# A change to a kernel

A Trainium2 kernel in raw Bass. Each change is traced through the code before it is run; then its result is given, and at the end why.

## The inputs

From the reference program:

~~~python
D_MODEL = 1024
BATCH = 1
SEQ = 256
DEPTH = 1
MIX_W = D_MODEL
HEAD_DIM = 64
ATTN_W = MIX_W // 2
N_ATTN_HEADS = ATTN_W // HEAD_DIM
N_KV_HEADS = 2
KV_W = N_KV_HEADS * HEAD_DIM
WINDOW = 128
BLOCK = 128
RET_W = MIX_W - ATTN_W
N_RET_HEADS = 4
RET_HEAD_DIM = RET_W // N_RET_HEADS
RET_CHUNK = 128
IN_W = ATTN_W + 2 * KV_W + 4 * RET_W
D_FF = 2816
CONV_WIDTH = 3
RMS_EPS = 1e-6
GN_EPS = 1e-6
MASK_VALUE = -1e30
CHUNK = 64
N_HEADS_A = 4
HEAD_DIM_A = 64
WIDTH_A = N_HEADS_A * 2 * HEAD_DIM_A
Q_BLOCK = 128
N_HEADS_B = 8
HEAD_DIM_B = 64
WIDTH_B = N_HEADS_B * HEAD_DIM_B
N_PREV_CHUNKS = 8
REL_CLIP = 128
IN_COLS = 3 * WIDTH_A + 3 * WIDTH_B + 2 * D_MODEL
N_EXPERTS = 32
TOP_K = 4
D_FF_2 = 1024
SWIGLU_ALPHA = 1.702
SWIGLU_LIMIT = 7.0
EXPERT_BLOCK = 128
DEEPNORM_ALPHA = (2 * DEPTH) ** 0.25
DEEPNORM_BETA = (8 * DEPTH) ** -0.25
LN_EPS = 1e-5
_drawn_inputs = setup_inputs
def setup_inputs(seed=0):
    out = dict(first_inputs(seed))
    for name, value in second_inputs(seed + 1).items():
        if name != "x":
            out[name + "_2"] = value
    return out
def setup_inputs(seed=0):
    import zlib
    import numpy as np
    out = dict(_drawn_inputs(seed))
    spreads = {}
    factors = {'mix_post_norm': 2.766,
     'ffn_pre_norm': 2.836,
     'conv_b': 5.997,
     'ffn_post_norm': 4.146,
     'b_gate_2': 8.0,
     'lambda_q1_2': 8.0,
     'lambda_k1_2': 8.0,
     'lambda_q2_2': 64.0,
     'lambda_k2_2': 52.688,
     'subln_w_2': 7.486,
     'rel_bias_2': 8.0,
     'w_branch_b_2': 2.949,
     'ln1_b_2': 2.677,
     'b_router_2': 19.418,
     'b_exp_in_2': 26.366,
     'b_exp_out_2': 8.0,
     'ln2_b_2': 2.85}
    for name, (base, spread) in spreads.items():
        noise = np.random.default_rng([zlib.crc32(name.encode()), seed]).standard_normal(out[name].shape)
        drawn = base * np.exp(spread * noise) if base else spread * noise
        out[name] = __import__('jax').numpy.asarray(drawn.astype(out[name].dtype))
    for name, factor in factors.items():
        out[name] = (out[name] * factor).astype(out[name].dtype)
    return out
~~~

## The kernel

This version passes the check below. Parts that the changes do not touch are left out, as marked.

~~~python
from contextlib import ExitStack
import numpy as np
import concourse.bass as bass
from concourse import mybir
F32 = mybir.dt.float32
BF16 = mybir.dt.bfloat16
I32 = mybir.dt.int32
U32 = mybir.dt.uint32
F32R = mybir.dt.float32r
ALU = mybir.AluOpType
ACT = mybir.ActivationFunctionType
AX = mybir.AxisListType
P = 128
D = 1024
SEQ = 256
T = SEQ // P
KD = D // P
HEAD = 64
RET_HEADS, RET_DIM = 4, 128
F_UP = 2816
NF = F_UP // P
E = 32
FE = 1024
XS = 32
# ... lines 25 to 32 left out
HALF = 512
KEYS = P + 2 * P
NEG = -1e30
RMS_EPS, GN_EPS, LN_EPS = 1e-6, 1e-6, 1e-5
ALPHA = 2.0 ** 0.25
LAM_INIT = 0.8 - 0.6
ALIBI_HEADS, BAND_HEADS = 4, 8
# ... lines 40 to 42 left out
IDENT, AEYE, FLIP, TRI, ONES, IOTA, OWN, EXPI, RANKS = 0, 128, 256, 384, 512, 640, 736, 769, 801
STAY = 833
MASK1, DECAY, ROTQ, ROTK = 0, KEYS, KEYS + 4 * KEYS, KEYS + 4 * KEYS + 512
TAB1 = KEYS + 4 * KEYS + 1024
TAP0, TAP1, PRE1, PRE2, BGATE, TAP2, CBIAS = 0, 44, 88, 96, 104, 120, 164
NCOL = 208
def tables():
    i, j = np.arange(P)[:, None], np.arange(P)[None, :]
    stay = np.zeros((P, STAY), np.float32)
# ... lines 52 to 69 left out
        at = DECAY + h * KEYS
# ... lines 71 to 78 left out
        for at, s in ((ROTQ, 1.0), (ROTK, RET_DIM ** -0.5)):
            t1[:, at + 256 * t:at + 256 * t + P] = s * np.cos(turn)
            t1[:, at + 256 * t + P:at + 256 * t + 256] = s * sign * np.sin(turn)
    alibi = np.zeros((P, ALIBI_HEADS, KEYS), np.float32)
# ... lines 83 to 87 left out
    return {"tab_stay": stay, "tab_mix1": t1, "tab_alibi": alibi}
EVENTS = """
x_in tab_stay_in tab1_in cols_in small_in router_in tab2_in rows_in rows_out toep_in toep_ps toep_ready ln12_in bias_in
# ... lines 91 to 101 stand in the diff
h1_ready final_ready out_done
own_ready picks_ready gather_ps xT_ready order_ready
gu_part gu_early g_ready u_ready gu_ready sig_ready a_ready aT_ps aT_ready source_ready back_ps back_ready y_part y_early y_ready combined
""".split()
def program(nc, ins, out):
    x_dram = ins["x"].rearrange("b (t p) d -> p (b t) d", p=P)
    out_dram = out.rearrange("b (t p) d -> p (b t) d", p=P)
    with ExitStack() as ctx:
# ... lines 110 to 113 left out
        FF_PLACE = 2048
        M2_PLACE = 20224
        W2 = 3
# ... lines 117 to 124 stand in the diff
        big_mem = ctx.enter_context(nc.sbuf_tensor("big_mem", [P, KD * 2 * FE + KD * D], F32))
        late = ctx.enter_context(nc.sbuf_tensor("late", [P, T * D], F32))
# ... lines 127 to 143 left out
        cols8 = [v.rearrange("p (k n) -> p k n", k=KD) for v in slot]
        rows4 = [v.rearrange("p (k n) -> p k n", k=4) for v in slot]
# ... lines 146 to 156 stand in the diff
            ("gateT", (16, SEQ)), ("oD", (T, HALF)), ("oaT", (4, SEQ)), ("obT", (4, SEQ)),
            ("junk", (T, P)), ("alibi", (ALIBI_HEADS, KEYS)), ("toep", (BAND_HEADS, SEQ))])
        assert sum(int(np.prod(v.shape[1:])) for v in m2.values()) <= M2_PLACE
        m2["tmp"] = m2["score"][:, 0, 0:2 * SEQ].rearrange("p (a n) -> p a n", a=2)
        at = sum(int(np.prod(m2[n].shape[1:])) for n in ("score", "turned", "qaT", "kaT", "va", "qbT", "kbT", "vb", "gateT"))
        toep_flipped = big_mem[:, at:at + BAND_HEADS * SEQ].rearrange("p (h k) -> p h k", h=BAND_HEADS)
# ... lines 163 to 167 left out
        hT_lo, = splits(("hT_lo", F32R, KD, SEQ))
        hT = sb("hT", KD, SEQ)
        mergedT = late[:].rearrange("p (k n) -> p k n", k=KD)
        h1 = late[:].rearrange("p (t d) -> p t d", t=T)
# ... lines 172 to 175 left out
        bc = sb("bc", 4, D)
        stay = sb("stay", STAY)
        stage = sb("stage", 2, P)
        cols = sb("cols", NCOL)
# ... lines 180 to 185 left out
        stat = sb("stat", 64)
        bn = sb("bn", 32)
# ... lines 188 to 194 left out
        gate = sb("gate", T, E + 1)
# ... lines 196 to 207 left out
        ident = stay[:, IDENT:IDENT + P]
# ... lines 209 to 211 left out
        ps = ctx.enter_context(nc.psum_tensor("ps", [P, 8, 512], F32))
        block = ctx.enter_context(nc.Block())
        def both(banks):
            return ps[:, banks:banks + 2, :].rearrange("p a b -> p (a b)")
        UP = 8
        def uses(n):
            return len([i for i in range(n % 3, n + 1, 3) if i != UP])
# ... lines 219 to 231 stand in the diff
            eng.wait_ge(s[f"slot{n % 3}_in"], 16 * uses(n))
        def w_cols(name, c0, n):
# ... lines 234 to 241 left out
        def _(sp):
            def load(n, src):
# ... lines 244 to 246 left out
                dst = kind[n % 3][:, :src.shape[1], :src.shape[2]]
# ... lines 248 to 277 left out
            with sp.Fori(1, NF // 2) as j:
                for u in range(2):
                    for g in range(2):
                        sp.wait_ge(s[f"lo{2 * u + g}"], j)
                        load_up(j, u, g)
            for c in range(6):
                if 9 + c == UP + 3:
                    sp.wait_ge(s["lo2"], NF // 2)
                load(9 + c, w_rows("w_down", 4 * c, min(4, NF - 4 * c)))
# ... lines 287 to 293 stand in the diff
            load(26, w_rows("w_branch_b_2", 0, 4))
            for n in range(2):
# ... lines 296 to 302 left out
            for part in range(3):
                sp.dma_start(moe["bias"][E * part:E * (part + 1), 0:2 * FE], ins["b_exp_in_2"][0]).then_inc(s["bias_in"], 16)
            sp.dma_start(moe["bias"][0:E, 2 * FE:], ins["b_exp_out_2"][0]).then_inc(s["bias_in"], 16)
            sp.wait_ge(s["counts_ready"], 1)
            done = sp.alloc_register("sp_done")
            sp.reg_mov(done, 0)
            sp.wait_ge(s["order_ready"], 1)
            with sp.Fori(1, E) as e:
                before = sp.value_load(order[0:1, bass.ds(e - 1, 1)], min_val=0, max_val=E - 1)
# ... lines 312 to 327 left out
        def _(pool):
            pool.wait_ge(s["rows_in"], 16)
            nc.gpsimd.tensor_copy(rows[0:BAND_HEADS, 0:PAD], rows[0:BAND_HEADS, PAD:PAD + 1].broadcast_to([BAND_HEADS, PAD])).then_inc(s["rows_ready"], 1)
# ... lines 331 to 337 stand in the diff
            nc.gpsimd.memset(moe["bias"], 0.0).then_inc(s["bias_zeroed"], 1)
            nc.gpsimd.memset(moe["gateT"], 0.0).then_inc(s["gateT_zeroed"], 1)
        @block.tensor
# ... lines 341 to 348 stand in the diff
                    for t in range(T):
                        last = nc.tensor.transpose(ps[:, k // 2, 256 * (k % 2) + P * t:256 * (k % 2) + P * (t + 1)],
                                                   src[:, t, P * k:P * (k + 1)], ident)
                    if k % 2:
# ... lines 353 to 358 stand in the diff
                for c in range(4):
# ... lines 360 to 364 left out
            def proj_tok(n, bank, waits):
# ... lines 366 to 466 left out
            for r in range(2):
                b = 4 + 2 * r
                pe.wait_ge(s["pv_out"], 3 + r)
                for m in range(2):
                    hd = 2 * r + m
# ... lines 472 to 474 left out
            for r in range(2):
                b = 4 + 2 * r
                pe.wait_ge(s["decay_ready"], r + 1)
                for m in range(2):
                    hd = 2 * r + m
                    v = [m1["vr"][:, t, P * hd:P * (hd + 1)] for t in range(T)]
                    w = m1["inner"][:, hd, :]
                    mm(ps[:, b, P * m:P * (m + 1)], w[:, 0:P], v[0], start=True, stop=True)
# ... lines 483 to 511 stand in the diff
                    for g in range(2):
# ... lines 513 to 547 stand in the diff
            def split_tok(n, bank, waits):
                pe.wait_ge(s["proj_act"], waits)
                for i in range(4):
                    p = 4 * (n - 15) + i
                    pe.wait_ge(s["m2_lo"], p + 1)
                    for z in range(2):
                        k = 2 * i + z
                        for t in range(T):
                            tok = slice(P * t, P * (t + 1))
                            mm(ps[:, bank + t, :], hT2_hi[:, k, tok], split_piece(w2_hi, p)[:, z, :], start=(k == 0), stop=False)
# ... lines 558 to 568 stand in the diff
            split_T(18, 2, 17)
# ... lines 570 to 606 left out
            for n in range(2):
                landed(pe, 27 + n)
                for t in range(T):
# ... lines 610 to 612 left out
                    if n == 1:
# ... lines 614 to 620 stand in the diff
                    last = mm(ps[:, 4, E * t:E * (t + 1)], hT[:, k, P * t:P * (t + 1)], router[:, k, :], start=(k == 0), stop=(k == KD - 1))
# ... lines 622 to 652 left out
            def gu(blocks, landed_all, tokens_all):
                def each(at, m, stationary, weights, start, stop):
                    w = D * m // P
                    bank = 4 + at // XS
# ... lines 657 to 676 left out
            def turn_a(at, m):
                w = D * m // P
                for c in range(w // P):
                    place = ps[:, 5, P * c:P * (c + 1)] if m > XS else ps[:, 4 + at // XS, SEQ + P * c:SEQ + P * (c + 1)]
# ... lines 681 to 783 left out
        def _(act):
            run = nc.scalar.activation
# ... lines 786 to 788 left out
            act.dma_start(stay[:], ins["tab_stay"]).then_inc(s["tab_stay_in"], 16)
            nc.scalar.preload_act_table(ACT.Sqrt)
            roots = [0]
            def root(place):
                roots[0] += 1
                act.wait_ge(s["square_ready"], roots[0])
                run(place, place, ACT.Sqrt).then_inc(s["root_ready"], 1)
            def norm_roots():
                for t in range(T):
                    root(bn[:, 16 * t + 13:16 * t + 14])
            def squares(src, n):
                for t in range(T):
# ... lines 801 to 814 stand in the diff
            def exps(u):
# ... lines 816 to 869 left out
            for t in range(T):
                act.wait_ge(s["proj_ps"], 10 + t)
                run(m1["gate"][:, t, :], ps[:, t, :], ACT.Silu).then_inc(s["proj_act"], 1)
            attend(4, 0, 4)
            copied(12, m1["qrT"].rearrange("p a b -> p (a b)"), both(2))
            attend(5, 0, 4)
# ... lines 876 to 904 stand in the diff
                for g in range(2):
                    f = 2 * j + u + NF * g
# ... lines 907 to 909 left out
            def gelu(j, u):
                act.wait_ge(s[f"conv{u}"], j + 2)
                run(ff["gelu"][:, u, :], ff["conv"][:, u, 0, :], ACT.Gelu_apprx_tanh).then_inc(s[f"gelu{u}"], 1)
            def y_high(j, u):
                act.wait_ge(s[f"y{u}"], j + 2)
                run(y_hi[:, bass.ds(2 * j + u, 1), :].rearrange("p a b -> p (a b)"), ff["y"][:, u, :], ACT.Copy).then_inc(s[f"y{u}_hi"], 1)
            def high_down(k):
                b = k % 4
                if b == 0:
                    landed(act, 9 + k // 4)
                act.wait_ge(s[f"step{b}"], NF // 2 + k // 4)
                run(w_hi[:, b, :], rows4[(9 + k // 4) % 3][:, b, :], ACT.Copy).then_inc(s[f"hi{b}"], 1)
# ... lines 922 to 932 left out
            nc.scalar.preload_act_table(ACT.Gelu_apprx_tanh)
# ... lines 934 to 965 stand in the diff
                high(p + 3)
                if n >= 17:
                    exps(n - 13)
                if n not in BY_ROWS:
                    act.wait_ge(s["m2_step"], p + 2)
                    copy(0, ps[:, bank, :]).then_inc(s["proj_act"], 1)
                high(p + 4)
                high(p + 5)
                act.wait_ge(s["m2_step"], p + 4)
                if n in BY_ROWS:
                    copy(0, ps[:, bank, :]).then_inc(s["proj_act"], 1)
                copy(1, ps[:, bank + 1, :]).then_inc(s["proj_act"], 1)
# ... lines 978 to 1008 left out
            for i in range(2):
                for g in range(2):
                    c = KD * g + 4 * i
                    v = m2["gateT"][:, c:c + 4, :].rearrange("p a b -> p (a b)")
# ... lines 1013 to 1019 stand in the diff
                run(gate[:, t, 0:E], lg[:, t, :], ACT.Exp, bias=ssum[:, t:t + 1]).then_inc(s["own_act"], 1)
            act.wait_ge(s["gateT_zeroed"], 1)
            act.wait_ge(s["gateT_ps"], 1)
            run(moe["gateT"][0:E, :], ps[0:E, 6, 0:SEQ], ACT.Copy).then_inc(s["gateT_ready"], 1)
            def part(name, at, m):
                return moe[name][:, KD * at:KD * at + D * m // P]
            def sigmoid(index, at, m):
                act.wait_ge(s["g_ready"], index + 1)
                run(part("sig", at, m), part("g", at, m), ACT.Sigmoid, scale=1.702).then_inc(s["sig_ready"], 1)
            def tokens_in(lo, hi, n):
                act.wait_ge(s["gather_ps"], n)
                run(moe["xT"][:, lo:hi, :].rearrange("p k m -> p (k m)"), ps[:, 7, 0:(hi - lo) * SLOTS], ACT.Copy).then_inc(s["xT_ready"], 1)
# ... lines 1032 to 1082 left out
        def _(dve):
            v = nc.vector
            chain = ctx.enter_context(nc.semaphore("dve_chain"))
            links, powers = [0], [0]
            def link(ins_):
# ... lines 1088 to 1094 stand in the diff
                    if scale is None:
# ... lines 1096 to 1110 stand in the diff
                dve.wait_ge(s["root_ready"], powers[0])
                link(v.reciprocal(dst, dst))
            def rms_h(n, sq):
                dve.wait_ge(s["sq_done"], sq)
                r = stat[:, 2 * n:2 * n + 2]
                power(r, r, 1.0 / D, RMS_EPS)
                for t in range(T):
                    last = v.tensor_scalar(h[:, t, :], x[:, t, :], stat[:, 2 * n + t:2 * n + t + 1], None, ALU.mult)
                last.then_inc(s["h_ready"], 1)
            def squared(place, scale, eps):
                powers[0] += 1
                v.tensor_scalar(place, place, scale, eps, ALU.mult, ALU.add).then_inc(s["square_ready"], 1)
                return powers[0]
# ... lines 1124 to 1141 stand in the diff
                    st = bn[:, 16 * t:16 * t + 12].rearrange("p (a c) -> p a c", a=2)
                    for a in range(2):
                        last = v.bn_stats(st[:, a, :], src(t)[:, HALF * a:HALF * (a + 1)])
                    link(last)
                    link(v.bn_aggr(mv[t], bn[:, 16 * t:16 * t + 12]))
                    taken[t] = squared(mv[t][:, 1:2], 1.0, LN_EPS)
                def scaled(t, place):
                    inverted(mv[t][:, 1:2], taken[t])
# ... lines 1150 to 1163 stand in the diff
                    if t and between is not None:
                        shifted(0, place).then_inc(ready, 1)
                    moments(t)
                    scaled(t, place)
                    if t or between is None:
                        shifted(t, place).then_inc(ready, 1)
            def softmax(u):
# ... lines 1171 to 1178 left out
                else:
                    hd = 2 * (u - 8)
                    v.scalar_tensor_tensor(sc[:, :, 0:P], raw[:, :, 0:P], HEAD ** -0.5, m2["toep"][:, hd:hd + 2, P:SEQ], ALU.mult, ALU.add)
                    link(v.scalar_tensor_tensor(sc[:, :, P:KEYS], raw[:, :, P:KEYS], HEAD ** -0.5, m2["toep"][:, hd:hd + 2, :], ALU.mult, ALU.add))
# ... lines 1183 to 1224 left out
            v.tensor_copy(m1["kva"], both(2)[:, 0:3 * SEQ]).then_inc(s["kva_ready"], 1)
            dve.wait_ge(s["tab1_in"], 16)
            dve.wait_ge(s["small_in"], 16 * 11)
            def rotate(raw, rot, at, need):
                dve.wait_ge(s["proj_act"], need)
                for t in range(T):
                    pair = lambda b: b[:, t, :].rearrange("p (h d z) -> p h d z", h=RET_HEADS, z=2)
# ... lines 1232 to 1237 left out
                        last = v.tensor_tensor(pair(m1["swap"])[:, :, :, z], pair(raw)[:, :, :, 1 - z],
                                               sin[:, :, z].unsqueeze(1).broadcast_to([P, RET_HEADS, RET_DIM // 2]), ALU.mult)
                    link(last)
                    last = v.tensor_tensor(rot[:, t, :], rot[:, t, :], m1["swap"][:, t, :], ALU.add)
# ... lines 1242 to 1252 left out
                v.tensor_tensor(m1["inner"][:, 2 * r:2 * r + 2, :], ps[:, b:b + 2, 0:KEYS], dec[:, 2 * r:2 * r + 2, :], ALU.mult).then_inc(s["decay_ready"], 1)
            dve.wait_ge(s["proj_act"], 10)
            mvs, taken = [stat[:, 16 + 8 * r:24 + 8 * r] for r in range(2)], []
# ... lines 1256 to 1265 left out
            for r in range(2):
                b, mv = 4 + 2 * r, mvs[r]
                inverted(mv[:, 1:8:2], taken[r])
                for i in range(4):
                    t, m = i // 2, i % 2
                    last = v.tensor_scalar(m1["ret"][:, t, P * (2 * r + m):P * (2 * r + m + 1)], ps[:, b, P * i:P * (i + 1)],
                                           mv[:, 2 * i:2 * i + 1], mv[:, 2 * i + 1:2 * i + 2], ALU.subtract, ALU.mult)
# ... lines 1273 to 1285 stand in the diff
                dve.sem_inc(s[f"y{u}_lo"], 1)
            fchain = ctx.enter_context(nc.semaphore("first_tap"))
            def low_down(k):
                b = k % 4
                dve.wait_ge(s[f"hi{b}"], NF // 2 + k // 4 + 1)
                v.tensor_tensor(w_lo[:, b, :], rows4[(9 + k // 4) % 3][:, b, :], w_hi[:, b, :].bitcast(F32), ALU.subtract).then_inc(s[f"lo{b}"], 1)
# ... lines 1292 to 1306 left out
            def y_low(j, u):
                place = lambda parts: parts[:, bass.ds(2 * j + u, 1), :].rearrange("p a b -> p (a b)")
                dve.wait_ge(s[f"y{u}_hi"], j + 1)
                v.tensor_tensor(place(y_lo), ff["y"][:, u, :], place(y_hi).bitcast(F32), ALU.subtract).then_inc(s[f"y{u}_lo"], 1)
            def dve_up(j, split_next):
# ... lines 1312 to 1317 left out
                taps(j, 1)
# ... lines 1319 to 1335 stand in the diff
            last.then_inc(s["own_dve"], 1)
            v.tensor_scalar(subw[:], subw[:], 1.0 - LAM_INIT, None, ALU.mult)
# ... lines 1338 to 1340 left out
            dve.wait_ge(s["tab2_in"], 16)
            dve.wait_ge(s["toep_ready"], 1)
# ... lines 1343 to 1347 left out
            for m in range(KD):
# ... lines 1349 to 1352 left out
                v.tensor_tensor(mergedT[:, m, :], mergedT[:, m, :], m2["tmp"][:, m % 2, :], ALU.add).then_inc(s["merged_ready"], 1)
            dve.wait_ge(s["ln12_in"], 64)
            def mixed_in(t):
# ... lines 1356 to 1362 stand in the diff
                    r = slice(E, 2 * E) if n == 0 else slice(2 * E, 3 * E)
# ... lines 1364 to 1366 left out
                    v.tensor_tensor(rest, rest, bias_parts[r, :], ALU.subtract).then_inc(s["bias_split"], 1)
# ... lines 1368 to 1425 left out
            def swiglu(index, at, m):
                w = D * m // P
                g, u, sig, a = (moe[z][:, KD * at:KD * at + w] for z in ("g", "u", "sig", "a"))
                bank = 4 + at // XS
# ... lines 1430 to 1528 left out
    arrays, ins = {}, {}
# ... lines 1530 to 1532 left out
        ins[name] = nc.dram_tensor("in_" + name, a.shape, F32, kind="ExternalInput").ap()
# ... lines 1534 to 1537 left out
~~~

## The check

Each version is built for the chip and then run in the instruction-level simulator with its race detector on. The run must end, and the outputs must be finite and agree with the reference within bounds. A version can fail by a data race, a semaphore race, a deadlock, NaN or inf, wrong values, a read of memory that it has not written, or a refusal by the build. The simulator fills memory that was never written with NaN and refuses most reads of bytes that still belong to an earlier tile.

## Change 1, to the kernel above

~~~diff
--- before.py
+++ after.py
@@ -91,11 +91,12 @@
 slot0_in slot1_in slot2_in up0_in up1_in
 own_act own_dve square_ready root_ready
 sq_done h_ready cols_ps cols_ready hT_ps hT_act hT_dve
+h_tile tile_ps tile_hi ffn_ps
 proj_ps proj_act kva_ready
 scores_ps biased exps_done probs_ready turn_ps turn_ev pv_ps pv_out
 rot_ready inner_ps decay_ready ret_ps ret_ready
 mixed_ps post_ready
-hi0 hi1 hi2 hi3 lo0 lo1 lo2 lo3 step0 step1 step2 step3 hT_hi hT_lo y0_hi y1_hi y0_lo y1_lo m2_hi m2_lo m2_step oD_ready
+hi0 hi1 hi2 hi3 lo0 lo1 lo2 lo3 step0 step1 step2 step3 hT_lo y0_hi y1_hi y0_lo y1_lo m2_hi m2_lo m2_step oD_ready
 aff0 aff1 conv0 conv1 gelu0 gelu1 y0 y1
 slot_used gates_ready branch_ps merged_ready out_ps
 rows_ready logits_ps sel_ready gates_done gateT_ps gateT_ready rank_ps counts_ready bias_zeroed bias_split gateT_zeroed
@@ -117,8 +118,8 @@
         def splits(*places):
             with ExitStack() as early:
                 return [early.enter_context(nc.sbuf_tensor(name, [P, *shape], dt)) for name, dt, *shape in places]
-        y_hi, y_lo, _, hT_hi, w_hi, w_lo = splits(
-            ("y_hi", F32R, NF, SEQ), ("y_lo", F32R, NF, SEQ), ("ff_place", F32, FF_PLACE),
+        y_hi, y_lo, early_piece, hT_hi, w_hi, w_lo = splits(
+            ("y_hi", F32R, NF, SEQ), ("y_lo", F32R, NF, SEQ), ("early_piece", F32R, 2, FF_PLACE // 2),
             ("hT_hi", F32R, KD, SEQ), ("w_hi", F32R, 4, D), ("w_lo", F32R, 4, D))
         _, w2_hi, w2_lo, hT2_hi = splits(
             ("m2_place", F32, M2_PLACE), ("w2_hi", F32R, W2, D), ("w2_lo", F32R, W2, D), ("hT2_hi", F32R, KD, SEQ))
@@ -146,11 +147,13 @@
         up_slot = [slot[2][:, 2048 * u:2048 * (u + 1)].rearrange("p (k g n) -> p k g n", k=KD, g=2) for u in range(2)]
         win = big_mem[:, 0:KD * 2 * FE].rearrange("p (k n) -> p k n", k=KD)
         wout = big_mem[:, KD * 2 * FE:].rearrange("p (k n) -> p k n", k=KD)
+        W_PLACE = 2 * NF * SEQ + FF_PLACE + KD * SEQ
+        GATE_END = 8 * KEYS + 4 * SEQ + 3 * SEQ + 8 * SEQ + T * HALF + KD * SEQ + T * HALF + RET_HEADS * KEYS + T * HALF
         attn = [("score", (2, 2 * KEYS)), ("turned", (2, 2 * KEYS))]
         m1 = carve(big_mem, attn + [
-            ("qT", (4, SEQ)), ("kva", (3 * SEQ,)), ("qraw", (T, HALF)), ("kraw", (T, HALF)), ("swap", (T, HALF)),
-            ("qrot", (T, HALF)), ("krot", (T, HALF)), ("qrT", (4, SEQ)), ("krT", (4, SEQ)), ("vr", (T, HALF)),
-            ("gate", (T, HALF)), ("inner", (RET_HEADS, KEYS)), ("ret", (T, HALF)), ("catT", (KD, SEQ)), ("tab", (TAB1,))])
+            ("qT", (4, SEQ)), ("kva", (3 * SEQ,)), ("qrT", (4, SEQ)), ("krT", (4, SEQ)), ("vr", (T, HALF)),
+            ("catT", (KD, SEQ)), ("ret", (T, HALF)), ("inner", (RET_HEADS, KEYS)), ("gate", (T, HALF)), ("spare", (W_PLACE - GATE_END,)),
+            ("qraw", (T, HALF)), ("kraw", (T, HALF)), ("swap", (T, HALF)), ("qrot", (T, HALF)), ("krot", (T, HALF)), ("tab", (TAB1,))])
         ff = carve(big_mem, [("splits", (2 * NF * SEQ,)), ("conv", (2, 2, SEQ)), ("gelu", (2, SEQ)), ("y", (2, SEQ))])
         m2 = carve(big_mem, attn + [
             ("qaT", (4, SEQ)), ("kaT", (4, SEQ)), ("va", (T, HALF)), ("qbT", (4, SEQ)), ("kbT", (4, SEQ)), ("vb", (T, HALF)),
@@ -219,13 +222,14 @@
         used = dict(enumerate([("proj_ps", c) for c in (2, 3, 5, 7, 9, 11)] + [("slot_used", 1), ("mixed_ps", 2), ("lo3", NF // 2)]
                               + [("lo3", NF // 2 + c) for c in range(1, 6)] + [("lo1", NF // 2 + 6)]
                               + [("m2_lo", 4 * c) for c in range(1, 11)] + [("branch_ps", KD)] * 2 + [("slot_used", 2)]))
+        first_piece = {w2_hi.name: early_piece[:, 0, :], w2_lo.name: early_piece[:, 1, :]}
         def quarter(parts, b):
             return parts[:, b, :].rearrange("p (k n) -> p k n", k=KD)
         def piece(p):
             n, i = 15 + p // 4, p % 4
             return cols8[n % 3][:, 2 * i:2 * i + 2, :] if n in BY_ROWS else cols8[n % 3][:, :, P * i:P * (i + 1)]
         def split_piece(parts, p):
-            v = parts[:, p % W2, :]
+            v = parts[:, p % W2, :] if p else first_piece[parts.name]
             return v.rearrange("p (k n) -> p k n", k=2 if 15 + p // 4 in BY_ROWS else KD)
         BY_ROWS = (17, 20)
         def landed(eng, n):
@@ -287,7 +291,7 @@
             for c in range(10):
                 load(15 + c, w_cols("w_in_2", HALF * c, HALF))
                 if c == 2:
-                    sp.wait_ge(s["h_ready"], 3)
+                    sp.wait_ge(s["h_tile"], 2 * T)
                     for i, name in enumerate(("ln1_g_2", "ln1_b_2", "ln2_g_2", "ln2_b_2")):
                         sp.dma_start(bc[:, i, :], ins[name].partition_broadcast(P).rearrange("p a d -> p (a d)")).then_inc(s["ln12_in"], 16)
             load(25, w_rows("w_branch_a_2", 0, 4))
@@ -331,7 +335,8 @@
             with pool.Fori(0, NF // 2) as j:
                 pool.wait_ge(s["hi3"], j + 1)
                 nc.gpsimd.tensor_tensor(quarter(w_lo, 3), up_slot[1][:, :, 1, :], quarter(w_hi, 3).bitcast(F32), ALU.subtract).then_inc(s["lo3"], 1)
-            for p in range(40):
+            pool.wait_ge(s["m2_lo"], 2)
+            for p in range(2, 40):
                 pool.wait_ge(s["m2_hi"], p + 1)
                 nc.gpsimd.tensor_tensor(split_piece(w2_lo, p), piece(p), split_piece(w2_hi, p).bitcast(F32), ALU.subtract).then_inc(s["m2_lo"], 1)
             pool.wait_ge(s["out_ps"], T)
@@ -341,8 +346,8 @@
         def _(pe):
             mm = nc.tensor.matmul
             def to_hT(n, src):
-                if n < 3:
-                    pe.wait_ge(s["h_ready"], n + 1)
+                if n == 0:
+                    pe.wait_ge(s["h_ready"], 1)
                 else:
                     pe.wait_ge(s["h1_ready"], T)
                 for k in range(KD):
@@ -353,6 +358,12 @@
                         last.then_inc(s["hT_ps"], 1)
                 pe.wait_ge(s["hT_act"], 4 * (n + 1))
                 pe.wait_ge(s["hT_dve"], 4 * (n + 1))
+            def turn_tile(n, t):
+                pe.wait_ge(s["h_tile"], T * n + t + 1)
+                for k in range(KD):
+                    last = nc.tensor.transpose(ps[:, 4 + 2 * t + k // 4, P * (k % 4):P * (k % 4 + 1)], h[:, t, P * k:P * (k + 1)], ident)
+                    if k % 4 == 3:
+                        last.then_inc(s["tile_ps"], 1)
             def proj_T(n, bank, w_of, waits):
                 landed(pe, n)
                 pe.wait_ge(s["proj_act"], waits)
@@ -483,29 +494,36 @@
                     mm(ps[:, b, SEQ + P * m:SEQ + P * (m + 1)], w[:, P:SEQ], v[0], start=True, stop=False)
                     last = mm(ps[:, b, SEQ + P * m:SEQ + P * (m + 1)], w[:, SEQ:KEYS], v[1], start=False, stop=True)
                 last.then_inc(s["ret_ps"], 1)
+            def mixed(n, t, lo, hi):
+                for k in range(lo, hi):
+                    last = mm(ps[:, 2 * t + n, :], m1["catT"][:, k, P * t:P * (t + 1)], cols8[(6 + n) % 3][:, k, :],
+                              start=(k == 0), stop=(k == KD - 1))
+                return last
+            pe.wait_ge(s["pv_out"], 4)
+            landed(pe, 6)
+            for t in range(T):
+                mixed(0, t, 0, 4)
             pe.wait_ge(s["ret_ready"], 2)
             for hd in range(RET_HEADS):
                 for t in range(T):
-                    last = nc.tensor.transpose(ps[:, hd // 2, 256 * (hd % 2) + P * t:256 * (hd % 2) + P * (t + 1)],
+                    last = nc.tensor.transpose(ps[:, 5 + 2 * (hd // 2), 256 * (hd % 2) + P * t:256 * (hd % 2) + P * (t + 1)],
                                                m1["ret"][:, t, P * hd:P * (hd + 1)], ident)
             last.then_inc(s["proj_ps"], 1)
+            landed(pe, 7)
+            for t in range(T):
+                mixed(1, t, 0, 4)
             pe.wait_ge(s["proj_act"], 13)
-            for n in range(2):
-                landed(pe, 6 + n)
-                for t in range(T):
-                    for k in range(KD):
-                        last = mm(ps[:, 2 - 2 * t + n, :], m1["catT"][:, k, P * t:P * (t + 1)], cols8[(6 + n) % 3][:, k, :],
-                                  start=(k == 0), stop=(k == KD - 1))
-                    if n == 1:
-                        last.then_inc(s["mixed_ps"], 1)
-                if n == 0:
+            for t in range(T):
+                last = mixed(0, t, 4, KD)
+                if t == T - 1:
                     last.then_inc(s["slot_used"], 1)
-            to_hT(1, h)
+                mixed(1, t, 4, KD).then_inc(s["mixed_ps"], 1)
+            for t in range(T):
+                turn_tile(0, t)
             def three(out, hi, lo, x_hi, x_lo, start, stop):
                 mm(out, hi, x_hi, start=start, stop=False)
                 mm(out, hi, x_lo, start=False, stop=False)
                 return mm(out, lo, x_hi, start=False, stop=stop)
-            pe.wait_ge(s["hT_lo"], 4)
             with pe.Fori(0, NF // 2) as j:
                 for u in range(2):
                     pe.wait_ge(s[f"conv{u}"], j + 1)
@@ -513,35 +531,52 @@
                         b = 2 * u + g
                         pe.wait_ge(s[f"lo{b}"], j + 1)
                         for k in range(KD):
+                            if u == 0 and g == 0 and k % 4 == 0:
+                                pe.wait_ge(s["hT_lo"], 3 * KD // 2 + k)
                             last = three(ps[:, 4 + u, SEQ * g:SEQ * (g + 1)], quarter(w_hi, b)[:, k, :], quarter(w_lo, b)[:, k, :],
                                          hT_hi[:, k, :], hT_lo[:, k, :], k == 0, k == KD - 1)
                         last.then_inc(s[f"step{b}"], 1)
-            for k in range(NF):
-                if k in (0, NF - 2):
-                    for u in range(2):
-                        pe.wait_ge(s[f"y{u}_lo"], NF // 2 + (k > 0))
+            def down(k, t):
                 b = k % 4
-                pe.wait_ge(s[f"lo{b}"], NF // 2 + k // 4 + 1)
-                for t in range(T):
-                    tok = slice(P * t, P * (t + 1))
-                    for n in range(2):
-                        col = slice(HALF * n, HALF * (n + 1))
-                        out_t = ps[:, 2 * t + n, :]
-                        mm(out_t, y_hi[:, k, tok], w_hi[:, b, col], start=(k == 0), stop=False)
-                        mm(out_t, y_hi[:, k, tok], w_lo[:, b, col], start=False, stop=False)
-                        last = mm(out_t, y_lo[:, k, tok], w_hi[:, b, col], start=False, stop=(k == NF - 1))
-                last.then_inc(s[f"step{b}"], 1)
+                tok = slice(P * t, P * (t + 1))
+                for n in range(2):
+                    col = slice(HALF * n, HALF * (n + 1))
+                    out_t = ps[:, 2 * t + n, :]
+                    mm(out_t, y_hi[:, k, tok], w_hi[:, b, col], start=(k == 0), stop=False)
+                    mm(out_t, y_hi[:, k, tok], w_lo[:, b, col], start=False, stop=False)
+                    last = mm(out_t, y_lo[:, k, tok], w_hi[:, b, col], start=False, stop=(k == NF - 1))
+                return last
+            for u in range(2):
+                pe.wait_ge(s[f"y{u}_lo"], NF // 2)
+            for k in range(NF - 4):
+                pe.wait_ge(s[f"lo{k % 4}"], NF // 2 + k // 4 + 1)
+                down(k, 0)
+                down(k, 1).then_inc(s[f"step{k % 4}"], 1)
+            for u in range(2):
+                pe.wait_ge(s[f"y{u}_lo"], NF // 2 + 1)
+            for k in range(NF - 4, NF):
+                pe.wait_ge(s[f"lo{k % 4}"], NF // 2 + k // 4 + 1)
+                last = down(k, 0)
+            last.then_inc(s["ffn_ps"], 1)
+            for k in range(NF - 4, NF):
+                last = down(k, 1)
+            last.then_inc(s["ffn_ps"], 1)
+            turn_tile(1, 0)
             pe.wait_ge(s["toep_in"], 16)
+            pe.wait_ge(s["post_ready"], 2 * T)
             for i in range(4):
-                last = mm(ps[:, 4 + i, :], stay[:, FLIP:FLIP + P], toep_flipped[:, 2 * i:2 * i + 2, :], start=True, stop=True)
-            last.then_inc(s["toep_ps"], 1)
-            to_hT(2, h)
+                last = mm(ps[:, i, :], stay[:, FLIP:FLIP + P], toep_flipped[:, 2 * i:2 * i + 2, :], start=True, stop=True)
+                if i % 2:
+                    last.then_inc(s["toep_ps"], 1)
+            turn_tile(1, 1)
             def split_T(n, bank, waits):
                 pe.wait_ge(s["proj_act"], waits)
                 for c in range(4):
                     p = 4 * (n - 15) + c
                     pe.wait_ge(s["m2_lo"], p + 1)
                     for k in range(KD):
+                        if p == 0 and k % 4 == 0:
+                            pe.wait_ge(s["hT_lo"], T * KD + 3 + k // 4)
                         last = three(ps[:, bank + c // 2, 256 * (c % 2):256 * (c % 2) + SEQ], split_piece(w2_hi, p)[:, k, :], split_piece(w2_lo, p)[:, k, :],
                                      hT2_hi[:, k, :], hT_lo[:, k, :], k == 0, k == KD - 1)
                     last.then_inc(s["m2_step"], 1)
@@ -558,11 +593,11 @@
                             mm(ps[:, bank + t, :], hT2_hi[:, k, tok], split_piece(w2_lo, p)[:, z, :], start=False, stop=False)
                             last = mm(ps[:, bank + t, :], hT_lo[:, k, tok], split_piece(w2_hi, p)[:, z, :], start=False, stop=(k == KD - 1))
                     last.then_inc(s["m2_step"], 1)
-            pe.wait_ge(s["hT_lo"], 8)
+            pe.wait_ge(s["toep_ready"], 1)
             split_T(15, 0, 13)
+            pe.wait_ge(s["toep_ready"], 2)
             split_T(16, 2, 13)
             pe.wait_ge(s["proj_act"], 17)
-            pe.wait_ge(s["toep_ready"], 1)
             attend(4, 4, 12)
             split_tok(17, 0, 15)
             attend(5, 4, 12)
@@ -614,7 +649,7 @@
                         last.then_inc(s["out_ps"], 1)
                 if n == 0:
                     last.then_inc(s["slot_used"], 1)
-            to_hT(3, h1)
+            to_hT(1, h1)
             pe.wait_ge(s["router_in"], 16)
             for t in range(T):
                 for k in range(KD):
@@ -801,14 +836,22 @@
                     last = run(h[:, t, :], src(t), ACT.Square, accum_out=stat[:, 2 * n + t:2 * n + t + 1])
                     last.then_inc(s["sq_done"], 1)
                 root(stat[:, 2 * n:2 * n + 2])
-            def act_hT(n, scale, high=None):
+            def act_hT(n, scale):
                 for k in (0, 1, 4, 5):
                     act.wait_ge(s["hT_ps"], 4 * n + k // 2 + 1)
                     sc = 1.0 if scale is None else cols[:, scale + k:scale + k + 1]
                     run(hT[:, k, :], ps[:, k // 2, SEQ * (k % 2):SEQ * (k % 2 + 1)], ACT.Copy, scale=sc).then_inc(s["hT_act"], 1)
-                    if high is not None and k % 2:
-                        act.wait_ge(s["hT_act"], 4 * n + (2 if k == 1 else 4))
-                        run(high[:, k - 1:k + 1, :], hT[:, k - 1:k + 1, :], ACT.Copy).then_inc(s["hT_hi"], 1)
+            def tile_high(t):
+                for k in range(KD):
+                    if k % 4 == 0:
+                        act.wait_ge(s["tile_ps"], 2 * t + k // 4 + 1)
+                    run(hT_hi[:, k, P * t:P * (t + 1)], ps[:, 4 + 2 * t + k // 4, P * (k % 4):P * (k % 4 + 1)], ACT.Copy,
+                        scale=cols[:, PRE2 + k:PRE2 + k + 1]).then_inc(s["tile_hi"], 1)
+            def tile_high2(t):
+                for q in range(2):
+                    act.wait_ge(s["tile_ps"], 2 * T + 2 * t + q + 1)
+                    run(hT2_hi[:, 4 * q:4 * q + 4, P * t:P * (t + 1)], ps[:, 4 + 2 * t + q, :].rearrange("p (k n) -> p k n", k=4),
+                        ACT.Copy).then_inc(s["tile_hi"], 1)
             def copied(n, dst, src):
                 act.wait_ge(s["proj_ps"], n)
                 run(dst, src, ACT.Copy).then_inc(s["proj_act"], 1)
@@ -876,29 +919,26 @@
             copied(13, m1["krT"].rearrange("p a b -> p (a b)"), both(2))
             for r in range(2):
                 root(stat[:, 17 + 8 * r:24 + 8 * r:2])
-            copied(14, m1["catT"][:, 4:8, :].rearrange("p a b -> p (a b)"), both(0))
+            copied(14, m1["catT"][:, 4:8, :].rearrange("p (r a) b -> p r (a b)", r=2), ps[:, 5:8:2, :])
             nc.scalar.preload_act_table(ACT.Sqrt)
-            for t in range(T):
-                act.wait_ge(s["mixed_ps"], t + 1)
-                run(h[:, t, :], both(2 - 2 * t), ACT.Square, accum_out=stat[:, 2 + t:3 + t]).then_inc(s["sq_done"], 1)
-                root(stat[:, 2 + t:3 + t])
-                if t == 0:
-                    act.wait_ge(s["post_ready"], 1)
-                    run(h[:, 0, :], x[:, 0, :], ACT.Square, accum_out=stat[:, 4:5]).then_inc(s["sq_done"], 1)
             def high_up(j, b):
                 u, g = b // 2, b % 2
                 act.wait_ge(s[f"up{u}_in"], 32 * j + 32)
                 if not isinstance(j, int):
                     act.wait_ge(s[f"step{b}"], j)
                 run(quarter(w_hi, b), up_slot[u][:, :, g, :], ACT.Copy).then_inc(s[f"hi{b}"], 1)
-            high_up(0, 0)
-            high_up(0, 1)
-            act.wait_ge(s["post_ready"], 2)
-            run(h[:, 1, :], x[:, 1, :], ACT.Square, accum_out=stat[:, 5:6]).then_inc(s["sq_done"], 1)
-            root(stat[:, 4:6])
-            act_hT(1, PRE2, hT_hi)
-            high_up(0, 2)
-            high_up(0, 3)
+            for q in range(4):
+                high_up(0, q)
+            for t in range(T):
+                act.wait_ge(s["mixed_ps"], t + 1)
+                run(h[:, t, :], both(2 * t), ACT.Square, accum_out=stat[:, 2 + t:3 + t]).then_inc(s["sq_done"], 1)
+                root(stat[:, 2 + t:3 + t])
+                if t == 1:
+                    tile_high(0)
+                act.wait_ge(s["post_ready"], t + 1)
+                run(h[:, t, :], x[:, t, :], ACT.Square, accum_out=stat[:, 4 + t:5 + t]).then_inc(s["sq_done"], 1)
+                root(stat[:, 4 + t:5 + t])
+            tile_high(1)
             def affine(j, u):
                 act.wait_ge(s[f"step{2 * u + 1}"], j + 1)
                 act.wait_ge(s[f"y{u}"], j + 1)
@@ -934,32 +974,39 @@
             with act.Fori(1, NF // 2) as j:
                 act_up(j - 1, lambda b: high_up(j, b))
             act_up(NF // 2 - 1, high_down)
-            for k in range(4, NF):
-                high_down(k)
-            nc.scalar.preload_act_table(ACT.Sqrt)
-            act.wait_ge(s["step1"], NF // 2 + 6)
-            act.dma_start(m2["alibi"], ins["tab_alibi"]).then_inc(s["tab2_in"], 16)
+            act.wait_ge(s["step3"], NF // 2)
             act.wait_ge(s["rows_out"], 16)
             toep = bass.AP(rows_dram[:, :].tensor, 1, [[1, P], [ROW, BAND_HEADS], [1, SEQ]])
             act.dma_start(toep_flipped, toep).then_inc(s["toep_in"], 16)
-            for t in range(T):
-                run(h[:, t, :], both(2 * t), ACT.Square, accum_out=stat[:, 6 + t:7 + t]).then_inc(s["sq_done"], 1)
-            for t in range(T):
-                root(stat[:, 6 + t:7 + t])
-            act.wait_ge(s["toep_ps"], 1)
-            run(m2["toep"].rearrange("p h k -> p (h k)"), ps[:, 4:8, :].rearrange("p a b -> p (a b)"), ACT.Copy).then_inc(s["toep_ready"], 1)
-            norm_roots()
+            for k in range(4, NF):
+                high_down(k)
             def high(p):
                 if p >= 40:
                     return
                 if p % 4 == 0:
                     landed(act, 15 + p // 4)
-                if p >= W2:
+                if p > W2:
                     act.wait_ge(s["m2_step"], p - W2 + 1)
                 run(split_piece(w2_hi, p), piece(p), ACT.Copy).then_inc(s["m2_hi"], 1)
-            for p in range(W2):
-                high(p)
-            act_hT(2, None, hT2_hi)
+            def toep_half(i):
+                act.wait_ge(s["toep_ps"], i + 1)
+                run(m2["toep"][:, 4 * i:4 * i + 4, :].rearrange("p h k -> p (h k)"), both(2 * i), ACT.Copy).then_inc(s["toep_ready"], 1)
+            high(0)
+            nc.scalar.preload_act_table(ACT.Sqrt)
+            for t in range(T):
+                act.wait_ge(s["ffn_ps"], t + 1)
+                run(h[:, t, :], both(2 * t), ACT.Square, accum_out=stat[:, 6 + t:7 + t]).then_inc(s["sq_done"], 1)
+                root(stat[:, 6 + t:7 + t])
+                if t == 1:
+                    act.dma_start(m2["alibi"], ins["tab_alibi"]).then_inc(s["tab2_in"], 16)
+                    act.wait_ge(s["post_ready"], 2 * T)
+                    tile_high2(0)
+                root(bn[:, 16 * t + 13:16 * t + 14])
+            toep_half(0)
+            tile_high2(1)
+            high(1)
+            toep_half(1)
+            high(2)
             def chunk(n, copy):
                 p = 4 * (n - 15)
                 bank = 0 if (n - 15) % 2 == 0 else 2
@@ -1013,7 +1060,7 @@
                     run(v, v, ACT.Sigmoid).then_inc(s["gates_ready"], 1)
             nc.scalar.preload_act_table(ACT.Sqrt)
             norm_roots()
-            act_hT(3, None)
+            act_hT(1, None)
             nc.scalar.preload_act_table(ACT.Exp)
             act.wait_ge(s["own_dve"], 2)
             for t in range(T):
@@ -1088,7 +1135,7 @@
                 links[0] += 1
                 ins_.then_inc(chain, 1)
                 dve.wait_ge(chain, links[0])
-            def dve_hT(n, scale, high=None):
+            def dve_hT(n, scale):
                 for k in (2, 3, 6, 7):
                     dve.wait_ge(s["hT_ps"], 4 * n + k // 2 + 1)
                     src = ps[:, k // 2, SEQ * (k % 2):SEQ * (k % 2 + 1)]
@@ -1096,15 +1143,18 @@
                         v.tensor_copy(hT[:, k, :], src).then_inc(s["hT_dve"], 1)
                     else:
                         v.tensor_scalar(hT[:, k, :], src, cols[:, scale + k:scale + k + 1], None, ALU.mult).then_inc(s["hT_dve"], 1)
-                    if high is not None and k % 2:
-                        dve.wait_ge(s["hT_dve"], 4 * n + (2 if k == 3 else 4))
-                        link(v.tensor_copy(high[:, k - 1:k + 1, :], hT[:, k - 1:k + 1, :]))
-                if high is not None:
-                    for q, done in ((0, 1), (1, 0), (2, 2), (3, 0)):
-                        if done:
-                            dve.wait_ge(s["hT_hi"], 2 * (n - 1) + done)
-                        pair = slice(2 * q, 2 * q + 2)
-                        v.tensor_tensor(hT_lo[:, pair, :], hT[:, pair, :], high[:, pair, :].bitcast(F32), ALU.subtract).then_inc(s["hT_lo"], 1)
+            def tile_low(t):
+                for k in range(KD):
+                    dve.wait_ge(s["tile_hi"], KD * t + k + 1)
+                    tok = slice(P * t, P * (t + 1))
+                    v.scalar_tensor_tensor(hT_lo[:, k, tok], ps[:, 4 + 2 * t + k // 4, P * (k % 4):P * (k % 4 + 1)], cols[:, PRE2 + k:PRE2 + k + 1],
+                                           hT_hi[:, k, tok].bitcast(F32), ALU.mult, ALU.subtract).then_inc(s["hT_lo"], 1)
+            def tile_low2(t):
+                for q in range(2):
+                    dve.wait_ge(s["tile_hi"], T * KD + 2 * t + q + 1)
+                    four = (slice(4 * q, 4 * q + 4), slice(P * t, P * (t + 1)))
+                    v.tensor_tensor(hT_lo[:, four[0], four[1]], ps[:, 4 + 2 * t + q, :].rearrange("p (k n) -> p k n", k=4),
+                                    hT2_hi[:, four[0], four[1]].bitcast(F32), ALU.subtract).then_inc(s["hT_lo"], 1)
             def power(dst, src, scale, eps):
                 powers[0] += 1
                 v.tensor_scalar(dst, src, scale, eps, ALU.mult, ALU.add).then_inc(s["square_ready"], 1)
@@ -1124,18 +1174,11 @@
             def inverted(place, n):
                 dve.wait_ge(s["root_ready"], n)
                 link(v.reciprocal(place, place))
-            def add_normed(n, sq, banks, vec):
-                r = [stat[:, 2 * n + t:2 * n + t + 1] for t in range(T)]
-                taken = {}
-                for t in range(T):
-                    if t not in taken:
-                        for i in range(t, T if sq[1] == sq[0] + 1 else t + 1):
-                            dve.wait_ge(s["sq_done"], sq[i])
-                            taken[i] = squared(r[i], 1.0 / D, RMS_EPS)
-                    inverted(r[t], taken[t])
-                    link(v.scalar_tensor_tensor(h[:, t, :], both(banks(t)), r[t], bc[:, vec, :], ALU.mult, ALU.mult))
-                    v.tensor_tensor(x[:, t, :], x[:, t, :], h[:, t, :], ALU.add).then_inc(s["post_ready"], 1)
-            def layer_norm(dst, src, g, b, ready, before=None, between=None):
+            def normed(n, t, vec):
+                r = stat[:, n + t:n + t + 1]
+                inverted(r, squared(r, 1.0 / D, RMS_EPS))
+                link(v.scalar_tensor_tensor(h[:, t, :], both(2 * t), r, bc[:, vec, :], ALU.mult, ALU.mult))
+            def layer_norm(dst, src, g, b, ready, before, between=None):
                 mv = [bn[:, 16 * t + 12:16 * t + 14] for t in range(T)]
                 taken = {}
                 def moments(t):
@@ -1150,14 +1193,6 @@
                     link(v.scalar_tensor_tensor(place[:, t, :], src(t), mv[t][:, 0:1], bc[:, g, :], ALU.subtract, ALU.mult))
                 def shifted(t, place):
                     return v.scalar_tensor_tensor(dst[:, t, :], place[:, t, :], mv[t][:, 1:2], bc[:, b, :], ALU.mult, ALU.add)
-                if before is None:
-                    for t in range(T):
-                        moments(t)
-                    for t in range(T):
-                        scaled(t, dst)
-                        last = shifted(t, dst)
-                    last.then_inc(ready, 1)
-                    return
                 place = dst if between is None else between
                 for t in range(T):
                     before(t)
@@ -1273,13 +1308,22 @@
                 link(last)
                 w = slice(SEQ * r, SEQ * (r + 1))
                 v.tensor_tensor(m1["ret"][:, :, w], m1["ret"][:, :, w], m1["gate"][:, :, w], ALU.mult).then_inc(s["ret_ready"], 1)
-            add_normed(1, (3, 5), lambda t: 2 - 2 * t, 0)
-            rms_h(2, 6)
             def low_up(j, b):
                 dve.wait_ge(s[f"hi{b}"], j + 1)
                 v.tensor_tensor(quarter(w_lo, b), up_slot[b // 2][:, :, b % 2, :], quarter(w_hi, b).bitcast(F32), ALU.subtract).then_inc(s[f"lo{b}"], 1)
-            low_up(0, 0)
-            dve_hT(1, PRE2, hT_hi)
+            for q in range(3):
+                low_up(0, q)
+            for t in range(T):
+                dve.wait_ge(s["sq_done"], 3 + 2 * t)
+                normed(2, t, 0)
+                v.tensor_tensor(x[:, t, :], x[:, t, :], h[:, t, :], ALU.add).then_inc(s["post_ready"], 1)
+                if t == 1:
+                    tile_low(0)
+                dve.wait_ge(s["sq_done"], 4 + 2 * t)
+                r = stat[:, 4 + t:5 + t]
+                power(r, r, 1.0 / D, RMS_EPS)
+                v.tensor_scalar(h[:, t, :], x[:, t, :], r, None, ALU.mult).then_inc(s["h_tile"], 1)
+            tile_low(1)
             for u in range(2):
                 dve.sem_inc(s[f"conv{u}"], 1)
                 dve.sem_inc(s[f"y{u}"], 1)
@@ -1319,17 +1363,33 @@
                 split_next(3)
                 gated(j, 1)
                 y_low(j, 1)
-            low_up(0, 1)
-            low_up(0, 2)
             with dve.Fori(1, NF // 2) as j:
                 dve_up(j - 1, lambda b: low_up(j, b) if b < 3 else None)
             dve_up(NF // 2 - 1, low_down)
             for k in range(4, NF):
                 low_down(k)
-            add_normed(3, (7, 8), lambda t: 2 * t, 1)
-            dve.wait_ge(s["post_ready"], 4)
-            layer_norm(h, lambda t: x[:, t, :], 2, 3, s["h_ready"])
-            dve_hT(2, None, hT2_hi)
+            def low(p):
+                dve.wait_ge(s["m2_hi"], p + 1)
+                v.tensor_tensor(split_piece(w2_lo, p), piece(p), split_piece(w2_hi, p).bitcast(F32), ALU.subtract).then_inc(s["m2_lo"], 1)
+            low(0)
+            for t in range(T):
+                dve.wait_ge(s["sq_done"], 7 + t)
+                normed(6, t, 1)
+                v.tensor_tensor(h[:, t, :], x[:, t, :], h[:, t, :], ALU.add).then_inc(s["post_ready"], 1)
+                dve.wait_ge(s["post_ready"], T + t + 1)
+                mv, st = bn[:, 16 * t + 12:16 * t + 14], bn[:, 16 * t:16 * t + 12].rearrange("p (a c) -> p a c", a=2)
+                for a in range(2):
+                    last = v.bn_stats(st[:, a, :], h[:, t, HALF * a:HALF * (a + 1)])
+                link(last)
+                link(v.bn_aggr(mv, bn[:, 16 * t:16 * t + 12]))
+                taken_t = squared(mv[:, 1:2], 1.0, LN_EPS)
+                if t == 1:
+                    tile_low2(0)
+                inverted(mv[:, 1:2], taken_t)
+                link(v.scalar_tensor_tensor(h[:, t, :], h[:, t, :], mv[:, 0:1], bc[:, 2, :], ALU.subtract, ALU.mult))
+                v.scalar_tensor_tensor(h[:, t, :], h[:, t, :], mv[:, 1:2], bc[:, 3, :], ALU.mult, ALU.add).then_inc(s["h_tile"], 1)
+            tile_low2(1)
+            low(1)
             for i in range(2):
                 link(v.tensor_tensor(lamv[:, 2 * i, :], lamv[:, 2 * i, :], lamv[:, 2 * i + 1, :], ALU.mult))
                 last = v.tensor_reduce(lam[:, i:i + 1], lamv[:, 2 * i, :], AX.X, ALU.add)
@@ -1356,7 +1416,7 @@
                 dve.wait_ge(s["out_ps"], t + 1)
                 link(v.scalar_tensor_tensor(x[:, t, :], h[:, t, :], ALPHA, both(2 * t), ALU.mult, ALU.add))
             layer_norm(h1, lambda t: x[:, t, :], 0, 1, s["h1_ready"], mixed_in, x)
-            dve_hT(3, None)
+            dve_hT(1, None)
             def bias_rest(*steps):
                 dve.wait_ge(s["bias_in"], 16 * 4)
                 for n in steps:
~~~

### Trace

1. Hunks in order.
- Events: adds `h_tile tile_ps tile_hi ffn_ps`, drops `hT_hi`.
- Splits: the 2048-word place becomes `early_piece`. `m1` is re-carved.
- `split_piece(parts, 0)` uses `early_piece`.
- SP: the `bc` reload waits on `h_tile`.
- Pool: pieces start at 2, after `m2_lo` 2.
- PE: `turn_tile`, early `mixed` halves, ret transposes in banks 5 and 7, staged `hT_lo` waits, the last four `down` steps split by token tile, toep in banks 0-3, `to_hT(1, h1)`.
- ACT: `tile_high`, `tile_high2`, reordered squares and roots, `high(0)` early, `toep_half`.
- DVE: `tile_low`, `tile_low2`, `normed`, layer norm in `h`, `low(0)`, `low(1)`.

2. Layout in words. `W_PLACE` = 11264+2048+2048 = 15360. `GATE_END` = 3072+1024+768+2048+1024+2048+1024+1536+1024 = 13568, so spare = 1792. Then qraw, kraw, swap and qrot fill 15360-19456, krot ends at 20480, tab at 23424, below 24576. `w_hi` is 15360-19456 and `w_lo` 19456-23552. The shapes agree.

3. Does `high_up(0, q)` overwrite a live buffer? It follows `copied(14, ...)`, whose `proj_ps` comes after `ret_ready` 2. Rotations, decay reads and the PE reads of qrot and krot are then over. Pool's quarter 3 is 22528-23424 within tab, the rotation tables only, and Pool waits for `hi3`. `catT` (7936-9984) and `gate` (to 13568) lie outside `w_hi` and `w_lo`. `hT_hi` (13312-15360) touches the tail of gate, but only after `tile_ps`.

4. Early `mixed`. After `pv_out` 4, banks 0 and 2 start at k=0 and banks 1 and 3 follow; each bank holds one open group. Are earlier readers of banks 2 and 3 finished? The krT copy precedes the inner products, which consume krT. The exact attention evacuations are left out, but `pv_out` 4 is the end of that chain. Transposes use banks 5 and 7, and ACT reads `ps[:, 5:8:2, :]` as [P,2,512], matching `(r a) b`. PE then waits for `proj_act` 13. `mixed_ps` 1 finishes banks 0 and 1, and 2 finishes banks 2 and 3. `slot_used` falls on the last slot-6 read.

5. First norm counts. `sq_done` is 2 beforehand. ACT gives stat 2, 4, 3, 5 at counts 3, 4, 5, 6; DVE waits 3, 4, 5, 6. Roots go in the same order. x is read by `tensor_scalar` only after `sq_done` 4 or 6, which ACT reaches past `post_ready`, so the same-engine read is fenced. `h_tile` 1 and 2 release the transposes into banks 4,5 and 6,7. `tile_ps` is 1..4 and `tile_hi` 1..16.

6. Do ACT and DVE meet in a bank? `tile_high(0)` increments `tile_hi` after k=0 and goes on to k=1, still in bank 4. `tile_low(0)` wakes at 1 and reads k=0 of bank 4. Nothing orders the DVE read of k=0 against the ACT read of k=1. The Trainium skill's PSUM page says that even two reads by different engines of one bank and quadrant collide on silicon. The bytes are only read, so no conflicting read/write pair exists; whether the simulator's detector counts read against read is not shown. The DVE reads do lag inside an open window, so this stays a risk rather than closing.

7. PE in the up loop waits `hT_lo` at 12 (k=0) and 16 (k=4). 12 means all of tile 0 and k 0..3 of tile 1; 16 is everything. Could `dve.sem_inc` on `conv` release bank 4 too early? Count 12 already covers the tile 0 reads, and the up loop uses banks 4 and 5 only.

8. Up and down counters. `low_up(0, 0..2)` plus Pool's quarter 3 give one each before `Fori`. For `down`, `y{u}_lo` 11 includes the initial increment, so pieces 0..19 exist and k up to 17 is safe; 12 is awaited before k=18. `high_down(21)` waits `step1` 16: 11 plus k=1,5,9,13,17. `high_down(20)` waits `step0` 16: k=0,4,...,16. All are produced by the loop to 17, so there is no hang.

9. `high(0)` writes 11264-12288, the conv place. Is DVE still reading conv? ACT is past `high_down(21)`, hence past PE `down(17, ...)`, which needs `low_down(17)`, behind `dve_up(10)` on the FIFO. `low(0)` writes 12288-13312 (gelu, y) after `m2_hi` 1, after ACT's own reads. gateT covers this place only in later chunks.

10. Toeplitz. `toep_flipped` is 13312-15360, the `hT_hi` place; `step3` 11 marks the last up product. PE waits `post_ready` 4 before writing banks 0-3, so squares and `normed` have finished with them. Halves cover heads 0-3 and 4-7. DVE still waits only `toep_ready` 1 while heads 4-7 come with 2. Is that a race? PE waits for 2 before `split_T(16, ...)`, and the band scores that DVE needs come later on PE, so for DVE's reads of heads 4-7 with those scores the order is transitive. Alibi (16640-18176) lands over `w_hi` only after `ffn_ps` 2.

11. Second norm. Roots on ACT: stat6, bn t0, stat7, bn t1; DVE squares in that order. `tile_high2(0)` waits `post_ready` 4, then `tile_ps` 5,6, fed by `h_tile` 3, so no cycle arises with `tile_low2(0)`. `h` = x+h is fenced by DVE waiting on `post_ready` 3 or 4. Unlike step 6, DVE takes a bank only after ACT has read it whole. `hT_lo` 17..20 comes as t0q0, t0q1, t1q0, t1q1, so PE's waits of 19 and 20 are right. SP reloads `bc` at `h_tile` 4, after its last reader.

12. Pieces. 1 and 2 write `w2_hi` 21248-23296 after the FFN. `high(3)` has no wait, yet slot 0 was never used, since piece 0 sits in `early_piece`. `high(4)` waits `m2_step` 2, piece 1's end. `m2_lo` is 1 and 2 from DVE, and Pool begins after 2, so the increments are ordered.

13. Remaining counts: `to_hT(1, h1)` expects `hT_ps` 5..8 and `hT_act`, `hT_dve` 8, which match. The new DVE operands take at most one PSUM input each and write SBUF. The final `layer_norm` call is left out.

14. Every counter and alias closes. The riskiest access is the shared bank 4 (and 6) of step 6. For the data itself, the line `dve.wait_ge(s["tile_hi"], KD * t + k + 1)` orders hi before lo, and both engines only read the bank. The forecast is a pass, with a bank conflict as the main alternative.

Verdict before the run: it passes the check (chance of passing: 66 in 100).

### Result

The version failed with a data race.

~~~text
PsumBankConflict: PSUM bank conflict (core 0): DVE READ(ps) and the earlier Activation READ(ps) both use PSUM bank 4, partitions 0-31, and nothing orders them: the earlier instruction is Activation instruction #69 and engine DVE is only synchronized with Activation instructions through #66.
Prior Instruction I-3336 : ACT Activation out=[dt.float32r@hT_hi_set+768:[[2048, 128], [1, 128]]] in=[dt.float32@ps_set+2432:[[4096, 128], [1, 128]], 0, dt.float32@cols_set+99:[[208, 128], [1, 1]], 0] func=ActivationFunctionType.Copy  update:S[tile_hi]++1
Current Instruction I-4180 : DVE TensorScalarPtr wait:S[tile_hi]>=1 out=[dt.float32r@hT_lo_set:[[2048, 128], [1, 128]]] in=[dt.float32@ps_set+2048:[[4096, 128], [1, 128]], dt.float32@cols_set+96:[[208, 128], [1, 1]], dt.float32@hT_hi_set:[[2048, 128], [1, 128]]] op0=AluOpType.mult reverse0=False op1=AluOpType.subtract reverse1=False apply_transpose=False is_tensor_scalar_addr=False is_scalar_tensor_tensor=True is_tensor_tensor_scan=False negate_second_output=False  update:S[hT_lo]++1
~~~

## Trying a fix

Step 6 found this fault: I-3336 is `tile_high(0)` reading k=3 (offset 2432 = 2048 + 384) and I-4180 is `tile_low(0)` reading k=0 at `tile_hi` 1, both in bank 4. Each DVE read must wait for the bank's fourth ACT read, as `tile_low2` already does.

~~~diff
--- before.py
+++ after.py
@@ -1146,5 +1146,5 @@
             def tile_low(t):
                 for k in range(KD):
-                    dve.wait_ge(s["tile_hi"], KD * t + k + 1)
+                    dve.wait_ge(s["tile_hi"], KD * t + 4 * (k // 4) + 4)
                     tok = slice(P * t, P * (t + 1))
                     v.scalar_tensor_tensor(hT_lo[:, k, tok], ps[:, 4 + 2 * t + k // 4, P * (k % 4):P * (k % 4 + 1)], cols[:, PRE2 + k:PRE2 + k + 1],
~~~

The waits become 4 and 8 for tile 0, 12 and 16 for tile 1, so ACT has left a bank before DVE reads it. ACT produces all these counts without waiting for `hT_lo`, so no cycle forms; the `hT_lo` counts stay 12 and 16 for PE. The main risk is a second fault that the first one hid in the later reordered norm, Toeplitz and piece code, where left-out lines limit the trace. Chance of passing: 77 in 100.

The patched version passed the check.

The pass bears out the overlap that step 6 named, and the one changed wait cures it; the patched version was not run on a chip. It gives up the overlap of ACT and DVE within a bank. "Each DVE read must wait" is too strong: an order or placement that keeps the engines apart would do as well. `tile_low2` waits for a single whole-bank ACT read, not a fourth one.

## Why change 1 failed

The deciding rule is from the Trainium skill's PSUM page: two engines must not access one bank and quadrant together, reads against reads included. Before the change `act_hT` read banks 0 and 2 and `dve_hT` banks 1 and 3, so no bank was shared. A chip is at risk too: the page measured ScalarE read with VectorE read raising `PSUM_COLLISION`, mostly with wrong data. This kernel was not run there.

The trace in hindsight. Step 6 reached the exact place and cited the page that forbids it. Its line "The bytes are only read, so no conflicting read/write pair exists" is true of the bytes but does not answer a bank rule, and the step rightly left the risk open; the result counts this PSUM bank conflict between two reads as a data race.

Step 14 is where the trace goes wrong. "Every counter and alias closes" contradicts the open risk of step 6, and `dve.wait_ge(s["tile_hi"], KD * t + k + 1)` orders the data as stated but is the wait that admits the overlap. The patched version changes that line alone. The step's "bank 4 (and 6)" is short as well: k 4 to 7 bring the same overlap into banks 5 and 7, which the changed wait also covers.

Step 11 had the contrast before the run: `tile_high2` increments once per whole bank. The numbers recounted in steps 2, 7, 8 and 12 hold.

To carry over. When a change makes two of TensorE, ScalarE and VectorE access one PSUM bank in the same quadrant, check that each access is ordered against every access of the other engine there that could run at the same time, not just against the one that produced the block being consumed; two reads conflict as well.
